# A change to a kernel

A Trainium2 kernel in raw Bass. Each change is traced through the code before it is run; then its result is given, and at the end why.

## The inputs

From the reference program:

~~~python
D_MODEL = 1024
BATCH = 1
SEQ = 1024
DEPTH = 1
EPS = 1e-6
MEM_LEN = 256
SSM_WIDTH = D_MODEL // 2
SSM_GROUP = 16
SSM_GROUPS = SSM_WIDTH // SSM_GROUP
SSM_STATE = 64
SGU_WIDTH = D_MODEL // 2
SGU_HEADS = 4
SGU_HEAD_DIM = SGU_WIDTH // SGU_HEADS
CHUNK = 128
XA_HEADS = 4
XA_HEAD_DIM = 128
XA_WIDTH = XA_HEADS * XA_HEAD_DIM
N_BRANCHES = 3
BRANCH_WIDTH = 512
IN_COLS = SSM_WIDTH + 2 * SGU_WIDTH + XA_WIDTH
N_GROUPS = 8
EXPERTS_PER_GROUP = 8
N_EXPERTS = N_GROUPS * EXPERTS_PER_GROUP
TOP_K = 2
D_FF_EXPERT = D_MODEL // 2
MOE_BLOCK = 128
kernel_name = "hybrid_s5_gmlp_memxattn_hmoe"
~~~

The reference program's inputs, by name, type and shape:

~~~text
x: float32 [1, 1024, 1024]
mem: float32 [1, 256, 1024]
g_mix: float32 [1, 1024]
g_mem: float32 [1, 1024]
w_in: float32 [1, 1024, 2048]
w_gate: float32 [1, 1024, 3072]
b_gate: float32 [1, 3072]
lam_re: float32 [1, 32, 64]
lam_im: float32 [1, 32, 64]
log_dt: float32 [1, 32]
b_re: float32 [1, 32, 64, 16]
b_im: float32 [1, 32, 64, 16]
c_re: float32 [1, 32, 16, 64]
c_im: float32 [1, 32, 16, 64]
d_skip: float32 [1, 512]
w_glu: float32 [1, 512, 1024]
b_glu: float32 [1, 1024]
g_sgu: float32 [1, 512]
w_spatial: float32 [1, 4, 128, 128]
b_spatial: float32 [1, 4, 128]
w_kv: float32 [1, 1024, 1024]
w_branch: float32 [1, 3, 512, 1024]
w_out: float32 [1, 1024, 1024]
g_ffn: float32 [1, 1024]
w_group: float32 [1, 1024, 8]
b_group: float32 [1, 8]
w_router: float32 [1, 1024, 64]
b_router: float32 [1, 64]
w1: float32 [1, 64, 1024, 512]
w3: float32 [1, 64, 1024, 512]
w2: float32 [1, 64, 512, 1024]
g_final: float32 [1024]
~~~

## The kernel

This version passes the check below. Parts that the changes do not touch are left out, as marked.

~~~python
from contextlib import ExitStack
import math
import concourse.bass as bass
from concourse import mybir
F32 = mybir.dt.float32
I32 = mybir.dt.int32
U32 = mybir.dt.uint32
ALU = mybir.AluOpType
ACT = mybir.ActivationFunctionType
AX = mybir.AxisListType
P = 128
D = 1024
KD = D // P
T = 1024
NT = T // P
# ... lines 16 to 30 left out
E = NG * PER
FF = 512
CAP = 32
QUARTERS = P // CAP
SLOTS = 4
TURNS = E // SLOTS
COLS = T // CAP
OUTS = 4
UNITS = E + 2 * T // CAP
SLOT_UNITS = TURNS + 2 * T // CAP
FIRST = 1000
LIGHT = 8
SPREAD_OVER = E - SLOTS - LIGHT
SPREAD = 47
ROUTES = E + NG
TILE_PAIRS = KD // 2
# ... lines 47 to 62 left out
class Steps:
    def __init__(self, eng, sem):
        self.eng, self.sem, self.base, self.n = eng, sem, 0, 0
    def __call__(self, ins):
        ins.then_inc(self.sem, 1)
        self.n += 1
        self.eng.wait_ge(self.sem, self.base + self.n)
    def enter(self, i, per):
        self.kept = self.base + self.n
        self.base, self.n = self.kept + i * per, 0
    def leave(self, turns, per):
        assert self.n == per, (self.n, per)
        self.base, self.n = self.kept + turns * per, 0
def program(nc, x, mem, g_mix, g_mem, w_in, w_gate, b_gate, lam_re, lam_im, log_dt, b_re, b_im,
# ... lines 77 to 79 left out
    with ctx:
        def sb(name, shape, dt=F32):
            return ctx.enter_context(nc.sbuf_tensor(name, shape, dt))
        def sem(name):
            return ctx.enter_context(nc.semaphore(name))
        act_bank = [ctx.enter_context(nc.psum_tensor(f"act_bank{i}", [P, 512], F32)) for i in range(4)]
        dve_bank = [ctx.enter_context(nc.psum_tensor(f"dve_bank{i}", [P, 512], F32)) for i in range(4)]
        norm_store = sb("norm_store", [P, KD * T])
        mid_store = sb("mid_store", [P, 8192])
        pair = {5: sb("unit5_6", [P, 8192]), 8: sb("unit8_9", [P, 8192])}
        unit = {n: sb(f"unit{n}", [P, 4096]) for n in (4, 7, 10)}
        for n in pair:
            unit[n], unit[n + 1] = pair[n][:, 0:4096], pair[n][:, 4096:8192]
        rows_store = sb("rows_store", [P, 4 * D])
        rows_in = [rows_store[:, D * s:D * (s + 1)] for s in range(2)]
        rows_norm = [rows_store[:, D * s:D * (s + 1)] for s in (2, 3)]
        gain_a = sb("gain_a", [P, D])
        gain_b = sb("gain_b", [P, D])
        lane_row = sb("lane_row", [P, W])
        spatialT = sb("spatialT", [P, HEADS, P])
        ident = sb("ident", [P, P])
        gate_bias = sb("gate_bias", [P, 3, KD])
        glu_bias = sb("glu_bias", [P, 2 * KW])
        sgu_gain = sb("sgu_gain", [P, KW])
        route_bias = sb("route_bias", [P, ROUTES])
        table_mark = sb("table_mark", [P, 2])
        route_mark = sb("route_mark", [P, 1])
        meansq = sb("meansq", [P, NT + NM])
        root = sb("root", [P, NT + NM])
        var = sb("var", [P, NT + NM])
        rstd = sb("rstd", [P, NT + NM])
        consts = sb("consts", [P, 2])
        soft = sb("soft", [P, 2, 3, HEADS])
        token_id = sb("token_id", [P, NT], I32)
        no_token = sb("no_token", [CAP, 1], I32)
        table_row = sb("table_row", [P, 2, NT], I32)
        y_row = sb("y_row", [P, 2, NT], I32)
        choice_w = sb("choice_w", [P, 2, NT])
# ... lines 118 to 123 stand in the diff
        h_late = norm_store[:, :].rearrange("p (i d) -> p i d", i=NT)
        x_rows = [mid_store[:, D * ((i + 4) % NT):D * ((i + 4) % NT + 1)] for i in range(NT)]
        XC = mid_store[:, 0:4096].rearrange("c (g n) -> c g n", g=G)
        XC_phase = mid_store[:, 0:4096].rearrange("c (g s h) -> c s g h", g=G, s=STEP)
        XC_quad = mid_store[:, 0:4096].rearrange("c (z q n) -> c z q n", z=2, q=QUADS)
        XC_turned = mid_store[:, 0:4096].rearrange("c (z q g s h) -> c z q s g h", z=2, q=QUADS, g=QP, s=STEP)
        YC = unit[5][:, :].rearrange("c (s z q g h) -> c z q s g h", s=STEP, z=2, q=QUADS, g=QP)
        YC_phase = unit[5][:, :].rearrange("c (s w) -> c s w", s=STEP)
        XC_skip = mid_store[:, 0:4096].rearrange("c (z q g s h) -> c z q g s h", z=2, q=QUADS, g=QP, s=STEP)
        CO = [unit[n][:, 0:PAIRS * 9 * GH].rearrange("p (j t h) -> p j t h", j=PAIRS, t=9) for n in (4, 9)]
        bc_store = unit[4][:, 2304:2304 + 6 * 256].rearrange("p (n j h) -> p n j h", n=6, j=PAIRS)
        B_in = [bc_store[:, n] for n in (0, 1)]
        B_bar = [bc_store[:, n] for n in (2, 3)]
        C_t = [bc_store[:, n] for n in (4, 5)]
        lam_v = unit[9][:, 2304:2304 + 60 * PAIRS].rearrange("p (n j) -> p n j", n=60)
        power = [unit[9][:, 3264 + 144 * r:3264 + 144 * (r + 1)].rearrange("p (j t) -> p j t", j=PAIRS)
                 for r in range(2)]
        lam_raw = unit[8][0:PAIRS, 0:2 * P].rearrange("j (n q) -> j n q", n=2)
        c_raw = unit[9][:, 3552:3552 + 512].rearrange("q (n p) -> q n p", n=4)
        BinT = unit[5][:, :].rearrange("p (j r q) -> p j r q", j=PAIRS, r=2)
        toep = unit[6][:, :].rearrange("p (g q) -> p g q", g=G)
        Lmat = [unit[8][:, 2048 * r:2048 * (r + 1)].rearrange("p (j t h) -> p j t h", j=PAIRS, t=STEP)
                for r in range(2)]
        phase = [rows_store[:, 2048 * r:2048 * (r + 1)].rearrange("p (j c) -> p j c", j=PAIRS)
                 for r in range(2)]
        phase_tmp = [b[:, HALF * n:HALF * (n + 1)] for b in (gain_a, gain_b) for n in range(2)]
        KT = unit[10][0:GH, :].rearrange("h (g t) -> h g t", g=G)
        prep_tmp = unit[10][:, :]
        UT = [unit[10][:, 1024 * s:1024 * (s + 1)].rearrange("p (g c) -> p g c", g=2 * QP) for s in range(2)]
        rot_tmp = [unit[10][:, 2048 + 512 * n:2048 + 512 * (n + 1)].rearrange("p (j c) -> p j c", j=QP)
# ... lines 154 to 170 left out
        glu_gate = [gain_a[:, HALF * s:HALF * (s + 1)] for s in range(2)]
# ... lines 172 to 175 left out
        br_sums = [[home.rearrange("p (k c) -> p k c", k=2) for home in (
            unit[n][:, 3584:3840], unit[n][:, 3840:4096], lane_row[:, 256 * s:256 * (s + 1)])]
            for s, n in enumerate((8, 5))]
# ... lines 179 to 187 left out
        Y1 = [gain_a[:, HALF * k:HALF * (k + 1)] for k in range(2)]
# ... lines 189 to 200 left out
        late = lane_row[:, :]
        exp_in, exp_out = late[:, 0:72], late[:, 72:144]
        n_units, all_ends = (late[:, 144 + E * n:144 + E * (n + 1)] for n in range(2))
        pos, base = (late[:, 400 + 16 * n:416 + 16 * n].rearrange("p (i c) -> p i c", i=NT) for n in range(2))
        gsum, den = late[:, 432:440], late[:, 440:448]
        row_of = late[:, 448:464].rearrange("p (i c) -> p i c", i=NT)
        now = spatialT[:, :, :].rearrange("p h t -> p (h t)")
        lg = now[:, 0:ROUTES]
        masked, trial = now[:, 72:136], now[:, 136:200]
        pick_now = now[:, 200:328].rearrange("p (c e) -> p c e", c=2)
        gtop, gmark = now[:, 328:329], now[:, 329:330]
        penalty = now[:, 330:338]
        top, mark = now[:, 338:340], now[:, 340:342]
        block_at, row_base = now[:, 342:344], [now[:, 344 + 2 * n:346 + 2 * n] for n in range(2)]
        key_row, lighter = now[0:E, 348:348 + E], now[0:E, 412:412 + E]
        placed = lighter
        in_order = now[0:1, 0:5 * E].rearrange("p (n e) -> p n e", n=5)
        id_col, open_col, base_col, key_col, rank_col, turn_col, place_col, rev_col = (
            by_expert[:, n:n + 1] for n in range(8))
        of_expert = by_expert[:, 8:11]
        spread_col = by_expert[:, 11:12]
        spatial_raw = mid_store[:, 0:512].rearrange("t (h s) -> t h s", h=HEADS)
        square_x = [b[:, :] for b in rows_norm]
        square_dump = now
        w13 = [b[:, :].rearrange("p (w k n) -> p w k n", w=2, k=KD) for b in (norm_store, pair[5], mid_store, pair[8])]
        w2s = [b[:, :].rearrange("p (k n) -> p k n", k=4) for b in (unit[7], unit[10], unit[4], rows_store)]
        FQ, DQ = FF // QUARTERS, D // QUARTERS
        xg = gain_b[0:CAP, :]
        xT = gain_a[:, 0:256].rearrange("p (k t) -> p k t", k=KD)
        silu_g = gain_a[:, 256:384]
        hid = gain_a[:, 384:512]
        hidT = gain_a[:, 512:640].rearrange("p (j t) -> p j t", j=QUARTERS)
        y_rows = [lane_row[:, 0:DQ], lane_row[:, DQ:2 * DQ], now[:, 0:DQ], now[:, DQ:2 * DQ]]
        y_bank = [act_bank[1], act_bank[2], act_bank[3], dve_bank[2]]
        y_pick = [[b[:, D * (2 * n + c):D * (2 * n + c + 1)] for c in range(2)]
                  for b in (mid_store, pair[8]) for n in range(4)]
        mix_out = [pair[5][:, D * b:D * (b + 1)] for b in range(OUTS)]
        square_out = pair[5][:, D * OUTS:D * (OUTS + 1)]
        choice_diag = pair[5][:, D * OUTS + D:D * OUTS + 2 * D].rearrange("p (i c t) -> p i c t", i=NT // 2, c=2)
        sum_bank = [[bank[:, :] for bank in (act_bank + dve_bank)[2 * n:2 * n + 2]] for n in range(NT // 2)]
        half_square = meansq[:, NT:NT + 1]
        final_gain = unit[7][:, 0:D]
        xf_dram = nc.dram_tensor("xf_rows", [T, D], F32, kind="Internal").ap()
        h_dram = nc.dram_tensor("h_rows", [T, D], F32, kind="Internal").ap()
        table_dram = nc.dram_tensor("expert_token_table", [E * T, 1], I32, kind="Internal").ap()
        table_of = table_dram.rearrange("(e p n) a -> e p (n a)", e=E, p=CAP)
        y_dram = nc.dram_tensor("unit_results", [UNITS * CAP, D], F32, kind="Internal").ap()
        act_filled, act_drained = sem("act_filled"), sem("act_drained")
        dve_filled, dve_drained = sem("dve_filled"), sem("dve_drained")
        act_step, dve_step, pool_step = sem("act_step"), sem("dve_step"), sem("pool_step")
        consts_made, masks_made = sem("consts_made"), sem("masks_made")
        x_loaded = [sem(f"x_loaded{s}") for s in range(2)]
        x_root, row_loaded = sem("x_root"), [sem(f"row{i}_loaded") for i in range(NT)]
        root_made = [sem(f"root_made{s}") for s in range(2)]
        row_normed = [sem(f"row_normed{s}") for s in range(2)]
        row_turned = [sem(f"row_turned{s}") for s in range(2)]
        gains_loaded, ssm_loaded, bias_loaded = sem("gains_loaded"), sem("ssm_loaded"), sem("bias_loaded")
        lam_loaded, dt_loaded = sem("lam_loaded"), sem("dt_loaded")
        gain_loaded = {n: sem(f"gain_{n}_loaded") for n in ("mem", "ffn", "final", "spatial")}
        h_stored = [sem(f"h_stored{s}") for s in range(2)]
        spatial_loaded, spatial_masked = sem("spatial_loaded"), sem("spatial_masked")
        idx_copied = sem("idx_copied")
        tok_gathered, tok_turned, xT_ready = sem("tok_gathered"), sem("tok_turned"), sem("xT_ready")
        w_loaded = {n: sem(f"w_{n}_loaded") for n in
                    ("ssm", "glu", "k", "vm", "q", "v", "u", "out_lo", "out_hi", "route")}
        gate_loaded = [sem(f"gate_loaded{s}") for s in range(2)]
        branch_loaded = [sem(f"branch_loaded{s}") for s in range(2)]
        weights_summed, terms_made, product_made = sem("weights_summed"), sem("terms_made"), sem("product_made")
        base_kept, gate_summed, gate_open = sem("base_kept"), sem("gate_summed"), sem("gate_open")
        br_weights_summed, br_terms_made, br_product_made = (
            sem("br_weights_summed"), sem("br_terms_made"), sem("br_product_made"))
        br_base_kept, br_summed = sem("br_base_kept"), sem("br_summed")
        powers_made, states_in_made = sem("powers_made"), sem("states_in_made")
        phase_seeded, phases_made = sem("phase_seeded"), sem("phases_made")
        sin_args, sin_made, tables_made, toep_made = (
            sem("sin_args"), sem("sin_made"), sem("tables_made"), sem("toep_made"))
        toep_cleared, results_cleared = sem("toep_cleared"), sem("results_cleared")
        skip_made, state_made, y_gelued = sem("skip_made"), sem("state_made"), sem("y_gelued")
        max_made, probs_made = sem("max_made"), sem("probs_made")
        v_normed, v_root, branch_b = sem("v_normed"), sem("v_root"), sem("branch_b")
        blended, xf_made, xf_stored = sem("blended"), sem("xf_made"), [sem(f"xf_stored{s}") for s in range(2)]
        table_cleared, routed, table_filled = sem("table_cleared"), sem("routed"), sem("table_filled")
# ... lines 283 to 288 stand in the diff
        up_loaded = [sem(f"up_loaded{s}") for s in range(SLOTS)]
        down_loaded = [sem(f"down_loaded{s}") for s in range(SLOTS)]
        per_slot = {n: [sem(f"{n}{s}") for s in range(SLOTS)] for n in
                    ("hid_ready", "hidT_ready", "y_ready", "y_drained", "y_stored")}
        gu_made, silu_made = sem("gu_made"), sem("silu_made")
        picked = [sem(f"picked{i}") for i in range(NT)]
        diag_made, half_summed, odd_summed, out_root = (
            sem("diag_made"), sem("half_summed"), sem("odd_summed"), sem("out_root"))
        out_made = [sem(f"out_made{z}") for z in range(2)]
        out_stored = [sem(f"out_stored{b}") for b in range(OUTS)]
        act_jobs, dve_jobs = {}, {}
        def plan(jobs, name, n):
            jobs[name] = sum(c for _, c in jobs.values()), n
        for family, rows in (
            (act_jobs, (("x0", 2), ("v0", 1), ("x2", 2), ("v1", 1), ("x4", 4), ("v2", 6), ("ssm_proj", STEP),
                        ("bin", 8), ("in0", 2), ("in1", 2), ("q0", 2), ("in2", 2), ("in3", 2), ("q2", 1), ("q3", 1),
                        ("q4", 1), ("ysT", STEP // 2), ("q5", 3),
                        ("glu_b", 6), ("mem", NM), ("glu_b6", 2), ("k", HEADS), ("vm0", 1), ("s0", 2), ("vm1", 1),
                        ("scores", 2 * NT - 2 + 2 * KW), ("xfT", 2 * NT))),
            (dve_jobs, (("x", NT), ("lam", 1), ("c", 1), ("kernel", 8), ("r0", 2), ("r1", 2), ("o0", 2), ("r2", 2),
                        ("o1", 2), ("r3", 2), ("o2", 2), ("o3", 2), ("ysT", STEP // 2),
                        ("glu_a", 6), ("mem", NM), ("glu_a6", 2), ("attend", 3 * NT + 1 + NT),
                        ("out", 4 * NT), ("counts", 1), ("order", 2))),
        ):
            for name, n in rows:
                plan(family, name, n)
        def job(jobs, name, i=0):
            return jobs[name][0] + i
        def jobs_end(jobs, name):
            return jobs[name][0] + jobs[name][1]
        def x_job(i):
            return job(act_jobs, f"x{0 if i < 2 else 2 if i < 4 else 4}", i - (0 if i < 2 else 2 if i < 4 else 4))
        def v_job(i):
            return job(act_jobs, f"v{i}") if i < 2 else job(act_jobs, "v2", i - 2)
        def q_job(n):
            return job(act_jobs, "q0", n) if n < 2 else job(act_jobs, f"q{n}") if n < 5 else job(act_jobs, "q5", n - 5)
        def glu_job(jobs, name, n):
            return job(jobs, name, n) if n < 6 else job(jobs, name + "6", n - 6)
        def score_job(i):
            return job(act_jobs, "scores", 3 * i - 3) if i else job(act_jobs, "s0")
        def u_job(i):
            return job(act_jobs, "scores", 3 * i + 2 if i < NT - 1 else 3 * i)
        def attend_job(i, n=0):
            return job(dve_jobs, "attend", 3 * i + (i >= 2) + max(0, i - 4) + n)
        def wT_job():
            return job(dve_jobs, "attend", 6)
        def mixing_job(i):
            return job(dve_jobs, "attend", 16 + 4 * i if i < 4 else 25 + i)
        def out_job(i):
            return job(dve_jobs, "out", 2 * i if i < 2 else 4 * i - 3)
        def logits_job(i):
            return job(dve_jobs, "out", 4 * i + 4 if i < NT - 1 else 4 * i + 1)
        def rank_job(i):
            return job(dve_jobs, "out", 4 * i + 7 if i < NT - 2 else 4 * NT - 2 + (i - NT + 2))
        br_bank = [dve_bank[(out_job(0) + b) % 4] for b in (2, 3, 1)]
        last_of = range(E - SLOTS, E)
# ... lines 345 to 360 stand in the diff
            x_tiles = x[0].rearrange("(i p) d -> i p d", p=P)
            def columns(w, a, n):
                return w[:, a:a + n].rearrange("(k p) n -> p k n", p=P)
            for i in range(NT):
                if i == 4:
                    sp.dma_start(w_v, columns(w_in[0], 2 * W, W)).then_inc(w_loaded["v"], 16)
                sp.dma_start(x_rows[i], x_tiles[i]).then_inc(row_loaded[i], 16)
            for n, v in enumerate((lam_re, lam_im)):
                for g2 in range(2):
                    sp.dma_start(lam_raw[:, n, 64 * g2:64 * g2 + 64], v[0].rearrange("(g j) p -> g j p", g=2)[g2]
                                  ).then_inc(lam_loaded, 16)
            for g2 in range(2):
                sp.dma_start(lam_v[64 * g2:64 * g2 + 64, 2], bc(log_dt[0].rearrange("(g j) -> g j", g=2)[g2], 0, 64),
                              allow_slow_non_contiguous=True).then_inc(dt_loaded, 16)
            for n, v in enumerate((b_re, b_im)):
                for g2 in range(2):
                    sp.dma_start(B_in[n][64 * g2:64 * g2 + 64], v[0].rearrange("(g j) p h -> g p j h", g=2)[g2]
                                  ).then_inc(ssm_loaded, 16)
            for n, v in enumerate((c_re, c_im)):
                for z in range(2):
                    for g2 in range(2):
                        sp.dma_start(c_raw[:, 2 * n + z, 64 * g2:64 * g2 + 64],
                                      v[0].rearrange("(g z j) h p -> z g (j h) p", z=2, g=2)[z, g2]
                                      ).then_inc(ssm_loaded, 16)
            sp.dma_start(w_ssm, columns(w_in[0], 0, W)).then_inc(w_loaded["ssm"], 16)
            sp.dma_start(lane_row[:, :], bc(d_skip[0], 0, P)).then_inc(bias_loaded, 16)
            sp.dma_start(gate_bias[:, :, :], b_gate[0].rearrange("(i m p) -> p i m", i=3, p=P),
                          allow_slow_non_contiguous=True).then_inc(bias_loaded, 16)
            sp.dma_start(glu_bias[:, :], b_glu[0].rearrange("(m p) -> p m", p=P),
                          allow_slow_non_contiguous=True).then_inc(bias_loaded, 16)
# ... lines 391 to 415 left out
            def gate_weights(n):
                at = (n // TILE_PAIRS) * D + 2 * P * (n % TILE_PAIRS)
                sp.dma_start(w_gate_s[n % 2], w_gate[0][:, at:at + 2 * P].rearrange("(k p) c -> p k c", p=P)
                             ).then_inc(gate_loaded[n % 2], 16)
            def branch_weights(n):
                at = 2 * P * (n % TILE_PAIRS)
                sp.dma_start(w_br_s[n % 2], w_branch[0][n // TILE_PAIRS][:, at:at + 2 * P].rearrange(
# ... lines 423 to 448 left out
            def expert(at):
                return (w1[0][at], w3[0][at]), w2[0][at]
            sp.wait_ge(blended, BLENDS)
            for i in range(2):
                sp.dma_start(rows_in[i][:, :], x_tiles[i]).then_inc(x_loaded[i], 16)
            sp.wait_ge(br_product_made, PRODUCTS * SETS)
            sp.dma_start(w_route[:, :, 0:NG], w_group[0].rearrange("(p k) n -> p k n", p=P)
                         ).then_inc(w_loaded["route"], 16)
            sp.dma_start(w_route[:, :, NG:], w_router[0].rearrange("(p k) n -> p k n", p=P)
                         ).then_inc(w_loaded["route"], 16)
            for e in range(2):
                up, down = expert(bass.ds(e, 1))
                expert_up(up, e)
                expert_down(down, e)
                for i in range(2 + 2 * e, 4 + 2 * e):
                    sp.wait_ge(h_stored[i % 2], 16 * (i // 2))
                    sp.wait_ge(xf_made, i - 1)
                    sp.dma_start(rows_in[i % 2][:, :], x_tiles[i]).then_inc(x_loaded[i % 2], 16)
            for i in range(6, NT):
                sp.wait_ge(h_stored[i % 2], 16 * (i // 2))
                sp.wait_ge(xf_made, i - 1)
                sp.dma_start(rows_in[i % 2][:, :], x_tiles[i]).then_inc(x_loaded[i % 2], 16)
            sp.wait_ge(dve_filled, out_job(NT - 1) + 2)
            up, down = expert(bass.ds(2, 1))
            expert_up(up, 2)
            expert_down(down, 2)
            up, down = expert(bass.ds(3, 1))
            expert_up(up, 3, halves=(0,))
            for s in range(2):
                sp.wait_ge(h_stored[s], 16 * (NT // 2))
                sp.wait_ge(xf_stored[s], 16 * (NT // 2))
            sp.wait_ge(act_filled, jobs_end(act_jobs, "xfT"))
# ... lines 481 to 499 stand in the diff
                sp.dma_start(h_late[:, i], h_dram[i * P:(i + 1) * P]).then_inc(row_loaded[i], 16)
            sp.wait_ge(per_slot["y_ready"][0], last)
            sp.dma_start(final_gain, bc(g_final, 0, P)).then_inc(gain_loaded["final"], 16)
            for i in range(NT):
                b = i % OUTS
                sp.wait_ge(out_made[i % 2], i // 2 + 1)
                sp.dma_start(out[0].rearrange("(i p) d -> i p d", p=P)[i], mix_out[b]).then_inc(out_stored[b], 16)
            for b in range(OUTS):
                sp.wait_ge(out_stored[b], 16 * NT // OUTS)
        @block.gpsimd
        def _(pool):
            step = Steps(pool, pool_step)
            step(nc.gpsimd.memset(ident[:, :], 0.0))
            nc.gpsimd.affine_select(out=ident[:, :], in_=ident[:, :], compare_op=ALU.not_equal, fill=1.0, base=0,
                                    pattern=[[-1, P]], channel_multiplier=1).then_inc(consts_made, 1)
            nc.gpsimd.memset(consts[:, 0:1], EPS).then_inc(consts_made, 1)
            nc.gpsimd.memset(consts[:, 1:2], math.pi / 2).then_inc(consts_made, 1)
            nc.gpsimd.memset(unit[6][:, :], 0.0).then_inc(toep_cleared, 1)
            nc.gpsimd.iota(token_id[:, :], [[P, NT]], base=0, channel_multiplier=1).then_inc(masks_made, 1)
            blank = now.bitcast(I32)
            nc.gpsimd.memset(no_token[:, :], T).then_inc(masks_made, 1)
            nc.gpsimd.memset(blank, T).then_inc(table_blank, 1)
            pool.wait_ge(table_blank, 1)
            pool.dma_start(table_dram.rearrange("(p n) a -> p (n a)", p=P), blank).then_inc(table_cleared, 16)
            def complex_mul(o, x, y, tmp):
                for dst, a, b, op in ((tmp[0], x[0], y[0], ALU.mult), (tmp[1], x[1], y[1], ALU.mult),
                                      (tmp[2], x[0], y[1], ALU.mult), (tmp[3], x[1], y[0], ALU.mult),
                                      (o[0], tmp[0], tmp[1], ALU.subtract), (o[1], tmp[2], tmp[3], ALU.add)):
                    step(nc.gpsimd.tensor_tensor(dst, a, b, op))
# ... lines 529 to 532 left out
            for z in range(2):
                rows = (E + z * (UNITS - E) // 2) * CAP
# ... lines 535 to 620 left out
            pool.dma_start(gain_a[:, :], bc(g_ffn[0], 0, P)).then_inc(gain_loaded["ffn"], 16)
            pool.wait_ge(br_product_made, PRODUCTS * SETS)
            step(nc.gpsimd.memset(ones, 1.0))
            nc.gpsimd.affine_select(out=lower, in_=ones, compare_op=ALU.is_gt, fill=0.0, base=0,
                                    pattern=[[1, P]], channel_multiplier=-1).then_inc(masks_made, 1)
            nc.gpsimd.iota(rev, [[-1, E]], base=FIRST, channel_multiplier=0,
                           allow_small_or_imprecise_dtypes=True).then_inc(masks_made, 1)
            nc.gpsimd.iota(id_col, [[0, 1]], base=0, channel_multiplier=1,
                           allow_small_or_imprecise_dtypes=True).then_inc(masks_made, 1)
            nc.gpsimd.memset(xg, 0.0).then_inc(tokens_cleared, 1)
            pool.wait_ge(table_cleared, 16)
            pool.wait_ge(masks_made, 2)
            pool.wait_ge(tokens_cleared, 1)
            pool.indirect_dma_start(xg, None, x[0], bass.IndirectOffsetOnAxis(ap=no_token[:, 0:1], axis=0),
                                    bounds_check=T - 1, oob_is_err=False).then_inc(tok_gathered, 16)
            for i in range(NT):
                pool.wait_ge(tile_routed, i + 1)
                for c in range(2):
                    pool.indirect_dma_start(
                        table_dram, bass.IndirectOffsetOnAxis(ap=table_row[:, c, i:i + 1], axis=0),
                        token_id[:, i:i + 1], None).then_inc(table_filled, 16)
            pool.wait_ge(routed, 1)
            def gather(idx, u):
                pool.wait_ge(tok_gathered, u * 16 + 16)
                pool.nop(nofuse=True)
                nc.gpsimd.tensor_copy(gather_idx[:, :], idx).then_inc(idx_copied, 1)
                pool.wait_ge(idx_copied, u + 1)
                pool.wait_ge(tok_turned, u + 1)
                pool.nop(nofuse=True)
# ... lines 650 to 664 stand in the diff
            last = [pool.value_load(spans[0:1, 1, e:e + 1], min_val=0, max_val=SLOT_UNITS) for e in last_of]
            for s in range(SLOTS):
                pool.wait_ge(per_slot["y_stored"][s], last[s] * (16 * QUARTERS) + 16 * QUARTERS)
            pool.nop(nofuse=True)
            for i in range(NT):
                for c in range(2):
                    pool.indirect_dma_start(y_pick[i][c], None, y_dram,
                                            bass.IndirectOffsetOnAxis(ap=y_row[:, c, i:i + 1], axis=0)
                                            ).then_inc(picked[i], 16)
        @block.tensor
        def _(pe):
            def act_bank_for(n):
                if n >= 4:
                    pe.wait_ge(act_drained, n - 3)
                return act_bank[n % 4]
            def dve_bank_for(n):
                if n >= 4:
                    pe.wait_ge(dve_drained, n - 3)
                return dve_bank[n % 4]
            def accumulate(out_, pairs, first=True):
                for n, (stationary, moving) in enumerate(pairs):
                    ins = nc.tensor.matmul(out_, stationary, moving, start=first and n == 0,
                                           stop=n == len(pairs) - 1)
                return ins
            def turn(bank, blocks, rows=P):
                for n, block_ in enumerate(blocks):
                    ins = nc.tensor.transpose(bank[:, n * rows:(n + 1) * rows], block_, ident[0:rows, 0:rows])
                return ins
            pe.wait_ge(consts_made, 3)
# ... lines 694 to 729 left out
            for q in range(QUADS):
                for g2 in range(2):
                    bank = dve_bank_for(job(dve_jobs, "kernel", 2 * q + g2))
                    lanes = slice(64 * g2, 64 * g2 + 64)
# ... lines 734 to 758 left out
            def chunk_out(q):
# ... lines 760 to 766 left out
                for g2 in range(2):
                    lanes = slice(64 * g2, 64 * g2 + 64)
# ... lines 769 to 887 left out
            def product(bank, stationary, moving, first, signal):
                for k in range(len(moving)):
                    ins = nc.tensor.matmul(bank[:, :], stationary[k], moving[k], start=first and k == 0,
# ... lines 891 to 1016 left out
            def turn_tokens(u):
                pe.wait_ge(tok_gathered, (u + 2) * 16)
                pe.nop(nofuse=True)
                turn(dve_bank[0], [xg[:, k * P:(k + 1) * P] for k in range(KD)], CAP).then_inc(tok_turned, 1)
            def work(c, s, u, t, first):
                pe.wait_ge(xT_ready, u + 1)
                pe.wait_ge(up_loaded[s], (t + 1) * UP_INC)
                for k in range(KD):
                    for h in range(QUARTERS):
                        ins = nc.tensor.matmul(
                            act_bank[0][h * CAP:(h + 1) * CAP, 0:2 * FQ].rearrange("t (w n) -> t w n", w=2), xT[:, k],
# ... lines 1028 to 1033 left out
                for j in range(QUARTERS):
                    for z in range(QUARTERS):
                        ins = nc.tensor.matmul(y_bank[s][z * CAP:(z + 1) * CAP, 0:DQ], hidT[:, j],
# ... lines 1037 to 1039 left out
            each_unit(pe, work)
            pe.sem_inc(gu_made, 1)
            pe.wait_ge(diag_made, 1)
            for i in range(0, NT, 2):
                pe.wait_ge(row_loaded[i], 32)
                pe.wait_ge(picked[i], 32)
                for z in range(2):
                    cols = slice(z * HALF, (z + 1) * HALF)
# ... lines 1048 to 1050 left out
        def _(act):
            step = Steps(act, act_step)
            act.dma_start(gain_a[:, :], bc(g_mix[0], 0, P)).then_inc(gains_loaded, 16)
# ... lines 1054 to 1177 left out
            for n in range(SETS):
                sum_a, sum_e = act_bank[0], act_bank[1]
                def open_gate(c, src, m):
                    at = 2 * (n % TILE_PAIRS) + m
                    nc.scalar.activation(gates[c], src, ACT.Sigmoid, bias=gate_bias[:, n // TILE_PAIRS, at:at + 1]
# ... lines 1183 to 1213 left out
                act.dma_start(h_dram[i * P:(i + 1) * P], rows_in[s][:, :]).then_inc(h_stored[s], 16)
                mean_root(rows_in[s][:, :], rows_norm[s][:, :], s)
                act.wait_ge(xf_made, i + 1)
                act.dma_start(xf_dram[i * P:(i + 1) * P], rows_norm[s][:, :]).then_inc(xf_stored[s], 16)
                for n in range(2):
                    if i >= 2:
                        act.wait_ge(dve_filled, logits_job(i - 2) + 1)
                    drain("xfT", 2 * i + n, xfT[s][:, 4 * n:4 * n + 4], shape=("p (k t) -> p k t", dict(k=4)))
            act.wait_ge(group_max, 1)
            nc.scalar.activation(exp_out, exp_in, ACT.Exp).then_inc(group_sum, 1)
            act.wait_ge(table_filled, 16 * 2 * NT)
            for s in range(SLOTS):
                act.dma_start(tokens[:, s], table_of[s]).then_inc(tokens_loaded[s], 16)
            act.wait_ge(routed, 1)
            act.wait_ge(weighted, 1)
            step(nc.scalar.activation(table_mark[:, 0:1], consts[:, 0:1], ACT.Silu))
            for s in range(SLOTS):
                act.sem_inc(per_slot["y_drained"][s], 1)
                act.sem_inc(per_slot["y_stored"][s], 16 * QUARTERS)
            def gate(units):
                act.wait_ge(gu_made, units)
                nc.scalar.activation(silu_g, act_bank[0][:, 0:FQ], ACT.Silu).then_inc(silu_made, 1)
            def unit_work(c, s, u, t, row_shift):
                gate(u + 2)
                act.wait_ge(per_slot["y_ready"][s], c + 1)
                act.wait_ge(per_slot["y_stored"][s], c * (16 * QUARTERS) + 16 * QUARTERS)
                nc.scalar.activation(y_rows[s], y_bank[s][:, 0:DQ], ACT.Copy).then_inc(per_slot["y_drained"][s], 1)
                act.wait_ge(per_slot["y_drained"][s], c + 2)
                row = in_sequence(c, row_shift - UNITS)
# ... lines 1243 to 1250 stand in the diff
                for z in range(2):
                    act.wait_ge(half_summed, i + z + 1)
                    step(nc.scalar.activation(square_out[:, z * HALF:(z + 1) * HALF], sum_bank[i // 2][z], ACT.Square,
                                              scale=D ** -0.5, accum_out=meansq[:, i:i + 1] if z else half_square))
                step(nc.scalar.activation(meansq[:, i:i + 1], meansq[:, i:i + 1], ACT.Identity, bias=half_square))
                act.wait_ge(odd_summed, i // 2 + 1)
                step(nc.scalar.activation(square_out, h_late[:, i + 1], ACT.Square, scale=D ** -0.5,
                                          accum_out=meansq[:, i + 1:i + 2]))
                nc.scalar.activation(root[:, i:i + 2], meansq[:, i:i + 2], ACT.Sqrt, bias=consts[:, 0:1]
                                     ).then_inc(out_root, 1)
        @block.vector
        def _(dve):
            v = nc.vector
            step = Steps(dve, dve_step)
            def inverse_root(a, b):
                at = slice(a, b)
                step(v.tensor_scalar(var[:, at], meansq[:, at], EPS, None, ALU.add))
                step(v.reciprocal(rstd[:, at], root[:, at]))
                step(v.tensor_tensor(var[:, at], var[:, at], rstd[:, at], ALU.mult))
                step(v.tensor_tensor(var[:, at], var[:, at], rstd[:, at], ALU.mult))
                step(v.tensor_scalar(var[:, at], var[:, at], -0.5, 1.5, ALU.mult, ALU.add))
                step(v.tensor_tensor(rstd[:, at], rstd[:, at], var[:, at], ALU.mult))
            def norm(dst, src, s, gain):
                return v.scalar_tensor_tensor(out=dst, in0=src, scalar=rstd[:, s:s + 1], in1=gain,
                                              op0=ALU.mult, op1=ALU.mult)
            dve.wait_ge(gains_loaded, 16)
            def drain(name, i, emit):
                n = job(dve_jobs, name, i)
                dve.wait_ge(dve_filled, n + 1)
                return emit(dve_bank[n % 4]).then_inc(dve_drained, 1)
            def x_norms(a, b):
                for i in range(a, b):
                    norm(x_rows[i], x_rows[i], i, gain_a[:, :]).then_inc(row_normed[i % 2], 1)
# ... lines 1284 to 1308 left out
            def exponential(xs, ks, rs, ps, scs):
# ... lines 1310 to 1319 left out
                step(v.tensor_copy(scs.bitcast(I32), ks))
                step(v.tensor_scalar(scs.bitcast(I32), scs.bitcast(I32), 23, None, ALU.logical_shift_left))
# ... lines 1322 to 1346 left out
            for r, n in enumerate((39, 37)):
# ... lines 1348 to 1438 left out
            def make_state(q):
                ph = [phase[r][:, q * QP:(q + 1) * QP] for r in range(2)]
                cut = slice(0, CH - 1)
# ... lines 1442 to 1572 left out
            def residual(i):
                s = i % 2
                dve.wait_ge(x_loaded[s], 16 * (2 + i // 2))
                for z in range(2):
                    n = out_job(i) + z
                    dve.wait_ge(dve_filled, n + 1)
                    cols = slice(z * HALF, (z + 1) * HALF)
                    v.tensor_tensor(rows_in[s][:, cols], dve_bank[n % 4][:, :], rows_in[s][:, cols], ALU.add
                                    ).then_inc(dve_drained, 1)
            def place(i):
# ... lines 1583 to 1588 left out
                ts(block_at, pos[:, i], CAP / 2 - 0.5, ALU.subtract, 1.0 / CAP, ALU.mult)
                ts(block_at, block_at, ROUND, ALU.add)
                ts(block_at, block_at, ROUND, ALU.subtract, float(1 - CAP * COLS), ALU.mult)
                row_at = row_base[i % 2]
                mac(row_at, pos[:, i], float(COLS), row_at)
# ... lines 1594 to 1619 left out
            ts(base_col, id_col, float(SLOTS), ALU.min)
            ts(open_col, id_col, float(SLOTS - 1), ALU.subtract, 0.0, ALU.max)
# ... lines 1622 to 1624 left out
            def row_norm(i):
# ... lines 1626 to 1628 left out
                norm(rows_norm[s].rearrange("p (k q) -> p k q", k=KD), rows_in[s].rearrange("p (q k) -> p k q", k=KD),
                     s, gain_a[:, :].rearrange("p (q k) -> p k q", k=KD)).then_inc(xf_made, 1)
# ... lines 1631 to 1650 left out
            ts(of_expert[:, 0:1], bank[0:E, E:E + 1], CAP / 2 - 0.5, ALU.add, 1.0 / CAP, ALU.mult)
            v.tensor_scalar(n_units, bank[:, 0:E], CAP / 2 - 0.5, 1.0 / CAP, ALU.add, ALU.mult
# ... lines 1653 to 1659 left out
            v.memset(key_row[:, 0:SLOTS], 1e9).then_inc(units_known, 1)
# ... lines 1661 to 1679 left out
            for s in range(SLOTS):
                step(v.tensor_tensor_scan(end_at[:, s:E:SLOTS], ones[0:1, 0:TURNS], n_at[:, s:E:SLOTS], 0.0,
# ... lines 1682 to 1686 left out
            ts(row_at0, row_at0, float(UNITS), ALU.add)
            v.tensor_copy(spans[0:1, 4], moved[:, 2]).then_inc(dve_drained, 1)
            dve.wait_ge(dve_drained, n + 1)
            v.tensor_copy(spans[0:1, 0:4], in_order[:, 1:5]).then_inc(routed, 1)
# ... lines 1691 to 1695 left out
            mac(row_of, base, float(CAP), pos)
# ... lines 1697 to 1704 left out
            def take_tokens(u):
                dve.wait_ge(tok_turned, u + 2)
                v.tensor_copy(xT, dve_bank[0][:, 0:KD * CAP].rearrange("p (k t) -> p k t", k=KD)
                              ).then_inc(xT_ready, 1)
            def unit_work(c, s, u, t, first):
                dve.wait_ge(silu_made, u + 1)
                v.tensor_tensor(hid, silu_g, act_bank[0][:, FQ:2 * FQ], ALU.mult).then_inc(per_slot["hid_ready"][s], 1)
                dve.wait_ge(per_slot["hid_ready"][s], c + 1)
                v.transpose(hidT, hid.rearrange("p (m j) -> p j m", j=QUARTERS)).then_inc(per_slot["hidT_ready"][s], 1)
                take_tokens(u + 1)
            take_tokens(0)
            each_unit(dve, unit_work)
# ... lines 1717 to 1720 left out
            def finish(i):
# ... lines 1722 to 1726 left out
                for z in range(2):
                    cols = slice(z * HALF, (z + 1) * HALF)
# ... lines 1729 to 1757 left out
~~~

## The check

Each version is built for the chip and then run in the instruction-level simulator with its race detector on. The run must end, and the outputs must be finite and agree with the reference within bounds. A version can fail by a data race, a semaphore race, a deadlock, NaN or inf, wrong values, a read of memory that it has not written, or a refusal by the build. The simulator fills memory that was never written with NaN and refuses most reads of bytes that still belong to an earlier tile.

## Change 1, to the kernel above

~~~diff
--- before.py
+++ after.py
@@ -118,6 +118,7 @@
         spans = sb("spans", [1, 5, E], I32)
         by_expert = sb("by_expert", [E, 12])
         tokens = sb("tokens", [CAP, SLOTS, COLS], I32)
+        last_tokens = sb("last_tokens", [CAP, SLOTS, COLS], I32)
         gather_idx = sb("gather_idx", [CAP, 1], I32)
         nT = norm_store[:, :].rearrange("p (k t) -> p k t", k=KD)
         nT_phase = norm_store[:, :].rearrange("p (k c s) -> p k s c", k=KD, s=STEP)
@@ -283,6 +284,7 @@
         table_blank, tile_routed, rows_picked, weighted = (
             sem("table_blank"), sem("tile_routed"), sem("rows_picked"), sem("weighted"))
         tokens_loaded = [sem(f"tokens_loaded{s}") for s in range(SLOTS)]
+        last_tokens_loaded = sem("last_tokens_loaded")
         units_known, order_known = sem("units_known"), sem("order_known")
         group_max, group_sum, hot_made = sem("group_max"), sem("group_sum"), sem("hot_made")
         tokens_cleared = sem("tokens_cleared")
@@ -345,16 +347,31 @@
         def in_sequence(c, shift):
             return nc.s_assert_within(c + shift, 0, UNITS - 1, skip_runtime_bounds_check_because=(
                 "the units of all experts are at most UNITS"))
-        def each_unit(eng, body, enter=None):
-            with eng.Fori(0, TURNS) as t:
+        def span_of(eng, at):
+            return (eng.value_load(spans[0:1, 0, at], min_val=0, max_val=SLOT_UNITS),
+                    eng.value_load(spans[0:1, 1, at], min_val=0, max_val=SLOT_UNITS),
+                    eng.value_load(spans[0:1, 2, at], min_val=0, max_val=2 * UNITS))
+        def position(e):
+            return slice(e, e + 1)
+        def each_unit(eng, body, enter=None, ahead=True):
+            def units(s, t, span, own):
+                first, end, shift = span
+                with eng.Fori(first, end) as c:
+                    body(c, s, in_sequence(c, shift), t, own)
+            if ahead:
+                last_spans = [span_of(eng, position(e)) for e in last_of]
+                last_owns = [enter(s, TURNS - 1, position(e)) if enter else None for s, e in enumerate(last_of)]
+            with eng.Fori(0, TURNS - 1) as t:
                 for s in range(SLOTS):
                     at = bass.ds(t * SLOTS + s, 1)
-                    first = eng.value_load(spans[0:1, 0, at], min_val=0, max_val=SLOT_UNITS)
-                    end = eng.value_load(spans[0:1, 1, at], min_val=0, max_val=SLOT_UNITS)
-                    shift = eng.value_load(spans[0:1, 2, at], min_val=0, max_val=2 * UNITS)
-                    own = enter(s, t, first) if enter else first
-                    with eng.Fori(first, end) as c:
-                        body(c, s, in_sequence(c, shift), t, own)
+                    span = span_of(eng, at)
+                    units(s, t, span, enter(s, t, at) if enter else None)
+            for s, e in enumerate(last_of):
+                if ahead:
+                    units(s, TURNS - 1, last_spans[s], last_owns[s])
+                else:
+                    span = span_of(eng, position(e))
+                    units(s, TURNS - 1, span, enter(s, TURNS - 1, position(e)))
         block = ctx.enter_context(nc.Block())
         @block.sync
         def _(sp):
@@ -481,19 +498,26 @@
             expert_down(down, 3)
             sp.wait_ge(rows_picked, 1)
             expert_up(up, 3, halves=(1,))
-            def refill(e, s):
-                first = sp.value_load(spans[0:1, 0, bass.ds(e, 1)], min_val=0, max_val=SLOT_UNITS)
-                chosen_expert = sp.value_load(spans[0:1, 4, bass.ds(e, 1)], min_val=0, max_val=E - 1)
+            for s, e in enumerate(last_of):
+                last_expert = sp.value_load(spans[0:1, 4, position(e)], min_val=0, max_val=E - 1)
+                sp.dma_start(last_tokens[:, s], table_of[bass.ds(last_expert, 1)].rearrange("e p n -> (e p) n")
+                             ).then_inc(last_tokens_loaded, 16)
+            def refill(at, s, listed=True):
+                first = sp.value_load(spans[0:1, 0, at], min_val=0, max_val=SLOT_UNITS)
+                chosen_expert = sp.value_load(spans[0:1, 4, at], min_val=0, max_val=E - 1)
                 up, down = expert(bass.ds(chosen_expert, 1))
                 sp.wait_ge(per_slot["hid_ready"][s], first)
-                sp.dma_start(tokens[:, s], table_of[bass.ds(chosen_expert, 1)].rearrange("e p n -> (e p) n")
-                             ).then_inc(tokens_loaded[s], 16)
+                if listed:
+                    sp.dma_start(tokens[:, s], table_of[bass.ds(chosen_expert, 1)].rearrange("e p n -> (e p) n")
+                                 ).then_inc(tokens_loaded[s], 16)
                 expert_up(up, s)
                 sp.wait_ge(per_slot["y_ready"][s], first)
                 expert_down(down, s)
-            with sp.Fori(1, TURNS) as t:
+            with sp.Fori(1, TURNS - 1) as t:
                 for s in range(SLOTS):
-                    refill(t * SLOTS + s, s)
+                    refill(bass.ds(t * SLOTS + s, 1), s)
+            for s, e in enumerate(last_of):
+                refill(position(e), s, listed=False)
             last = sp.value_load(spans[0:1, 1, E - SLOTS:E - SLOTS + 1], min_val=0, max_val=SLOT_UNITS)
             sp.wait_ge(per_slot["hid_ready"][0], last)
             for i in range(NT):
@@ -650,15 +674,20 @@
                 pool.indirect_dma_start(xg, None, xf_dram,
                                         bass.IndirectOffsetOnAxis(ap=gather_idx[:, 0:1], axis=0),
                                         bounds_check=T - 1, oob_is_err=False).then_inc(tok_gathered, 16)
-            def unit_work(c, s, u, t, first):
+            def unit_work(c, s, u, t, own):
+                first, lists = own
                 column = nc.s_assert_within(c - first, 0, COLS - 1, skip_runtime_bounds_check_because=(
                     "an expert has at most T tokens"))
-                gather(tokens[:, s, bass.ds(column, 1)], u)
-            def expert_tokens(s, t, first):
-                pool.wait_ge(tokens_loaded[s], (t + 1) * 16)
+                gather(lists[:, s, bass.ds(column, 1)], u)
+            def expert_tokens(s, t, at):
+                first = pool.value_load(spans[0:1, 0, at], min_val=0, max_val=SLOT_UNITS)
+                if isinstance(t, int):
+                    pool.wait_ge(last_tokens_loaded, 16 * SLOTS)
+                else:
+                    pool.wait_ge(tokens_loaded[s], (t + 1) * 16)
                 pool.nop(nofuse=True)
-                return first
-            each_unit(pool, unit_work, expert_tokens)
+                return first, last_tokens if isinstance(t, int) else tokens
+            each_unit(pool, unit_work, expert_tokens, ahead=False)
             units = (pool.value_load(spans[0:1, 1, E - 1:E], min_val=0, max_val=SLOT_UNITS)
                      + pool.value_load(spans[0:1, 2, E - 1:E], min_val=0, max_val=UNITS))
             gather(no_token[:, :], units)
@@ -1243,8 +1272,8 @@
                 for z in range(QUARTERS):
                     act.dma_start(y_dram[bass.ds(row * CAP, CAP), z * DQ:(z + 1) * DQ],
                                   y_rows[s][z * CAP:(z + 1) * CAP]).then_inc(per_slot["y_stored"][s], 16)
-            def result_rows(s, t, first):
-                return act.value_load(spans[0:1, 3, bass.ds(t * SLOTS + s, 1)], min_val=0, max_val=2 * UNITS)
+            def result_rows(s, t, at):
+                return act.value_load(spans[0:1, 3, at], min_val=0, max_val=2 * UNITS)
             gate(1)
             each_unit(act, unit_work, result_rows)
             for i in range(0, NT, 2):
~~~

### Trace

1. The diff, hunk by hunk.
 - A new SBUF tensor `last_tokens`, `[CAP, SLOTS, COLS]` int32, 512 bytes per partition.
 - A new semaphore `last_tokens_loaded`.
 - `each_unit`: the turn loop covers 0..14, and turn 15 is unrolled after it. With `ahead=True`, the spans of the last four experts are loaded into registers at the start.
 - SP: after `rows_picked`, four DMAs copy rows of `table_of` to `last_tokens`. The refill loop covers 1..14, then four static refills run with `listed=False`.
 - Pool: `expert_tokens` loads `first` itself and chooses `tokens` or `last_tokens`. It passes `ahead=False`.
 - ACT: `result_rows` takes a slice `at`.

2. Space. Per partition: `norm_store` 32768, `mid_store` 32768, two pairs 65536, three units 49152, `rows_store` 16384, two gains 8192, `lane_row` 2048, `spatialT` 2048, `ident` 512. That is 209408.
 Biases add 96+32+16+288 = 432. Marks, statistics, `consts` and `soft` add 8+4+160+8+96 = 276. Integer and choice rows add 32+4+64+64+64 = 228. `spans` adds 1280, `by_expert` 48, `tokens` 512, `gather_idx` 4. The sum is 212188 unpadded, with W = 512, KW = 4, HEADS = 4 and NM = 2 inferred from the inputs.
 With `last_tokens` it is 212700. The Trainium skill's SBUF page gives about 208 KiB usable, which is 212992. If small tensors round up to 32 bytes, the padding is about 260 and the total 212960. It is very tight, but on these figures it fits.

3. Does the turn arithmetic of the tail hold? E = 64, TURNS = 16, `last_of` = 60..63. Slot s in turn 15 is position 60+s, which equals 15*4+s, so the loop's `bass.ds(t * SLOTS + s, 1)` continues exactly. `units` runs `Fori(first, end)` for each slot in the same order on every engine, so the order of u is unchanged. In the tail t is the int 15, so `(t + 1) * UP_INC` is 16*UP_INC. SP supplies turn 0 directly, 1..14 in the loop and 15 in the static refills, 16 loads per slot. Closed.

4. Are early span loads safe? The `ahead` loads stand where the first turn's loads stood, at the head of `each_unit`. ACT has done `act.wait_ge(routed, 1)`, and `routed` is raised by the copy into `spans[0:1, 0:4]`. Nothing printed rewrites `spans` after that. The PE's wait is left out, but its first span read stays at the same point. ACT holds 16 registers, PE and DVE 12. The Trainium skill does not say how many registers an engine has.

5. Does any body use the old `first`? ACT takes `row_shift` from `result_rows`. DVE's printed `unit_work` does not touch `first`. The PE's lines 1028 to 1033 and 1037 to 1039 are left out, so a use there cannot be ruled out or assumed. Pool unpacks `first, lists = own`, matching `return first, last_tokens if isinstance(t, int) else tokens`; the tuple's second item is the conditional. Closed on the printed lines.

6. Semaphore counts. `tokens_loaded[s]`: ACT's load gives 16, SP's turns 1..14 bring it to 240. Pool waits `(t + 1) * 16` for t = 0, 7, 14: 16, 128, 240. Each SP load into `tokens[:, s]` follows `hid_ready[s] >= first`, so earlier units of that slot have been gathered. `last_tokens_loaded` gets four DMAs of 16, and Pool waits only for 64, the whole total, so a shared semaphore does not leave a partial count ambiguous. Closed.

7. Who writes `last_tokens` before Pool reads it? The four SP DMAs cover slots 0..3 in full, `[CAP, COLS]` each, and Pool waits for 64. The SBUF side closes. The source side remains: what orders those DMAs after the writes of `table_dram`?

8. Writers of `table_dram`: the clearing DMA (`table_cleared`) and then 16 indirect DMAs on Pool, each after `pool.wait_ge(tile_routed, i + 1)` and each with `.then_inc(table_filled, 16)`. Completion of all is `table_filled` = 256.
 The printed reader that guards itself is ACT: `act.wait_ge(table_filled, 16 * 2 * NT)` before `act.dma_start(tokens[:, s], table_of[s])`.

9. SP's path before the new DMAs: `sp.wait_ge(act_filled, jobs_end(act_jobs, "xfT"))`, `expert_down(down, 3)`, `sp.wait_ge(rows_picked, 1)`, `expert_up(up, 3, halves=(1,))`, then
 `sp.dma_start(last_tokens[:, s], table_of[bass.ds(last_expert, 1)]...)`.
 None of these waits names `table_filled`. The `xf_stored` and `h_stored` waits concern other DRAM tensors.

10. Did the old read have cover? Yes: the refill of turn 1 stands behind `sp.wait_ge(per_slot["hid_ready"][s], first)`. With `first` at least 1, a unit of that slot has run, and the chain goes back: `hid_ready`, `silu_made`, `gu_made`, `xT_ready`, `tok_turned`, `tok_gathered`, Pool's `tokens_loaded` wait, ACT's load, `table_filled` = 256. The new preload comes ahead of every `hid_ready` wait, so it loses that chain and gets no replacement.

11. Could `rows_picked` carry `table_filled` indirectly? Its increment is left out. DVE's printed tail writes `spans`, raises `routed` and makes `row_of` from `base` and `pos`, none of which depends on the table's contents. ACT raises `group_sum` before its `table_filled` wait, so a DVE wait on `group_sum` carries nothing either. Pool waits for `routed` after issuing its scatters, the wrong direction. `tile_routed` orders DVE before the scatter, not the scatter before SP.
 Could the DMA rings order it? The Trainium skill's DMA page says nothing orders DMAs across the 16 engines and that only the completion semaphore gives order; the scatters are on Pool's queue and the reads on SP's.

12. Consequence: SP's read of expert rows of `table_dram` and Pool's scatters are unordered. The scatter of tile 7 may still be in flight when SP reads. Timing may well let the scatters land first, as counting and ordering follow the last `tile_routed`, so values could be right, but the detector sees a write and a read of the same DRAM tensor with no wait between.

13. Weighing. The first fault met is the preload from `table_of` without `table_filled`, a DRAM race regardless of values unless an unseen line of DVE before `rows_picked` waits for the table. The tight SBUF and the register load are lesser risks for the build. The forecast is a data race on `table_dram`.

Verdict before the run: it fails with a data race (chance of passing: 30 in 100).

### Result

The version was refused by the build.

~~~text
AssertionError: ran out of SBUF while allocating tensor last_tokens (dt.int32[32, 4, 32]); need 512B, have 416B (base=228928, top=229344)
  line 1785, in kernel: program(nc, *args)
  line 121, in program: last_tokens = sb("last_tokens", [CAP, SLOTS, COLS], I32)
  line 82, in sb: return ctx.enter_context(nc.sbuf_tensor(name, shape, dt))
~~~

## Trying a fix

The message gives `last_tokens` 512B as needed, with 416B left between base=228928 and top=229344: 96B short, and `gather_idx` is still to be allocated after it. The 512B are SLOTS * COLS = 4 * 32 int32 words on each of 32 partitions. The line that sets this off is `last_tokens = sb(...)`; step 2 concluded that it fits. One repair is to supply 512B already owned and idle. During the units the printed views of `gain_a` end at column 640, and its gain has been read by the last `xf_made`, so columns 896 to 1023 can hold the lists. That leaves `tokens` apart. The build also hid the unordered table read of steps 9 and 10: SP needs its own `table_filled` wait at 256 before the preload.

~~~diff
--- before.py
+++ after.py
@@ -119,5 +119,5 @@
         by_expert = sb("by_expert", [E, 12])
         tokens = sb("tokens", [CAP, SLOTS, COLS], I32)
-        last_tokens = sb("last_tokens", [CAP, SLOTS, COLS], I32)
+        last_tokens = gain_a[0:CAP, D - SLOTS * COLS:D].bitcast(I32).rearrange("p (s n) -> p s n", s=SLOTS)
         gather_idx = sb("gather_idx", [CAP, 1], I32)
         nT = norm_store[:, :].rearrange("p (k t) -> p k t", k=KD)
@@ -499,4 +499,5 @@
             sp.wait_ge(rows_picked, 1)
             expert_up(up, 3, halves=(1,))
+            sp.wait_ge(table_filled, 16 * 2 * NT)
             for s, e in enumerate(last_of):
                 last_expert = sp.value_load(spans[0:1, 4, position(e)], min_val=0, max_val=E - 1)
~~~

No new bytes are allocated, so `gather_idx` fits as before. SP's `xf_stored` waits follow every read of the gain, and `table_filled` at 256 orders all 16 scatters before the reads; those scatters need nothing that SP issues later. The risks are a left-out view on the last 128 columns of `gain_a`, a use of `first` in the left-out PE lines, and the registers held by the early spans. A pass is more likely than not. Chance of passing: 73 in 100.

The patched version passed the check.

The run confirms that the kernel builds and passes with the view in `gain_a` and the added wait; it was not run on a chip. The view cures the shortage. No run tested the wait alone: the first try's "the unordered table read" guesses at what raises `rows_picked`, and "every read of the gain" reaches into left-out lines. The patch gives up a preload that could start before the scatters land.

## Why change 1 failed

Bass reserves a tensor's bytes on all 128 partitions, however few it occupies, and the build stops at the first allocation that does not fit below the allocator's limit. That limit comes from the message and the tensor's size from the code. Before the change, the space that was left had to hold only `gather_idx`.

For the DRAM table, the Trainium skill's DMA page gives the rule: a read of what an earlier DMA wrote needs a wait on that DMA's completion semaphore. Where `first` is at least 1, the `hid_ready` chain had protected SP's reads.

On a chip. The build refuses this version, so no program exists and nothing reaches a chip.

The trace in hindsight. Step 2 went wrong. It ended "It is very tight, but on these figures it fits", comparing 212960 with 212992. It took the skill page's "about 208 KiB" as an exact limit and trusted a margin of 32 bytes.

Its list of tensors and its 260 bytes of padding recount correctly. However, from a start of 16384 the top in the message leaves only 212960, and the reported base lies 128 bytes beyond that start plus the padded sum up to `tokens`, 212416. The printed tensors do not explain those 128 bytes. A margin of 32 bytes under an approximate limit should have put the build refusal first. Step 13 weighed wrongly: it called the tight SBUF a lesser risk and forecast a data race, and the build refused the version before any race could be looked for.

Step 10's "`first` at least 1" was asserted without a printed line that proves it. The race of steps 8 to 12 was never run: the patched version already has the `table_filled` wait, so its pass does not show whether the race was there without it.

To carry over. When a change adds an SBUF tensor to a nearly full kernel, charge its free-dimension bytes to every partition, pad each tensor, and treat a margin of tens of bytes under the approximate 208 KiB figure as a likely refusal by the build.
